# A change to a kernel

A Trainium2 kernel in Tile. Each change is traced through the code before it is run; then its result is given, and at the end why.

## The inputs

From the reference program:

~~~python
D_MODEL = 1024
BATCH = 1
SEQ = 2048
DEPTH = 1
GRID_W = 64
NA_W = D_MODEL // 2
NA_HEAD_DIM = 64
NA_HEADS = NA_W // NA_HEAD_DIM
NA_KH = 8
NA_KW = 16
ML_W = D_MODEL // 2
ML_HEADS = 4
ML_HEAD_DIM = ML_W // ML_HEADS
MIX_W = NA_W + ML_W
ML_CHUNK = 64
CONV_W = 5
EPS = 1e-6
IN_SPLITS = (NA_W,) * 4 + (ML_W,) * 5 + (ML_HEADS,) * 4
IN_W = 4 * NA_W + 5 * ML_W + 4 * ML_HEADS
kernel_name = 'hybrid_natten2d_bimlstm_block'
_drawn_inputs = setup_inputs
def setup_inputs(seed: int = 0) -> dict:
    key = jax.random.key(seed)
    ks = jax.random.split(key, 14)
    D = D_MODEL
    x = jax.random.normal(ks[0], (BATCH, SEQ, D), jnp.float32)
    c = jax.random.normal(ks[1], (BATCH, D), jnp.float32)
    w_ada = jax.random.normal(ks[2], (DEPTH, D, 3 * D), jnp.float32) * (0.5 * D ** -0.5)
    b_ada = jax.random.normal(ks[3], (DEPTH, 3 * D), jnp.float32) * 0.02
    norm_w = 1.0 + 0.1 * jax.random.normal(ks[4], (DEPTH, D), jnp.float32)
    w_in = jax.random.normal(ks[5], (DEPTH, D, IN_W), jnp.float32) * (D ** -0.5)
    n_main = 4 * NA_W + 5 * ML_W
    fgate_base = jnp.linspace(3.0, 6.0, ML_HEADS, dtype=jnp.float32)
    gk = jax.random.split(ks[6], 5)
    b_in = jnp.concatenate([
        0.02 * jax.random.normal(gk[0], (DEPTH, n_main), jnp.float32),
        0.1 * jax.random.normal(gk[1], (DEPTH, ML_HEADS), jnp.float32),
        fgate_base + 0.1 * jax.random.normal(gk[2], (DEPTH, ML_HEADS), jnp.float32),
        0.1 * jax.random.normal(gk[3], (DEPTH, ML_HEADS), jnp.float32),
        fgate_base + 0.1 * jax.random.normal(gk[4], (DEPTH, ML_HEADS), jnp.float32),
    ], axis=-1)
    conv_w = jax.random.normal(ks[7], (DEPTH, CONV_W, 2 * ML_W), jnp.float32) * (CONV_W ** -0.5)
    conv_b = 0.02 * jax.random.normal(ks[8], (DEPTH, 2 * ML_W), jnp.float32)
    rpb = 0.1 * jax.random.normal(ks[9], (DEPTH, NA_HEADS, 2 * NA_KH - 1, 2 * NA_KW - 1), jnp.float32)
    ml_norm_w = 1.0 + 0.1 * jax.random.normal(ks[10], (DEPTH, ML_W), jnp.float32)
    w_out = jax.random.normal(ks[11], (DEPTH, MIX_W, D), jnp.float32) * (MIX_W ** -0.5)
    final_norm_w = 1.0 + 0.1 * jax.random.normal(ks[12], (D,), jnp.float32)
    return {'x': x, 'c': c, 'w_ada': w_ada, 'b_ada': b_ada, 'norm_w': norm_w, 'w_in': w_in,
            'b_in': b_in, 'conv_w': conv_w, 'conv_b': conv_b, 'rpb': rpb, 'ml_norm_w': ml_norm_w,
            'w_out': w_out, 'final_norm_w': final_norm_w}
def setup_inputs(seed=0):
    import zlib
    import numpy as np
    out = dict(_drawn_inputs(seed))
    spreads = {}
    factors = {'b_ada': 3.871, 'norm_w': 2.874, 'conv_b': 49.926, 'rpb': 8.0, 'ml_norm_w': 3.844}
    for name, (base, spread) in spreads.items():
        noise = np.random.default_rng([zlib.crc32(name.encode()), seed]).standard_normal(out[name].shape)
        drawn = base * np.exp(spread * noise) if base else spread * noise
        out[name] = __import__('jax').numpy.asarray(drawn.astype(out[name].dtype))
    for name, factor in factors.items():
        out[name] = (out[name] * factor).astype(out[name].dtype)
    return out
~~~

## The kernel

This version passes the check below. Parts that the changes do not touch are left out, as marked.

~~~python
import itertools
from contextlib import ExitStack
import concourse.bass as bass
import concourse.tile as tile
from concourse import mybir
from concourse.masks import make_identity
F32 = mybir.dt.float32
F32R = mybir.dt.float32r
AF = mybir.ActivationFunctionType
ALU = mybir.AluOpType
PSUM = bass.MemoryType.PSUM
DRAM = bass.MemoryType.DRAM
P = 128
D = 1024
T = 2048
KT = D // P
NG = 4
GT = 512
GRID_W = 64
# ... lines 20 to 35 left out
PR_NR = [11, 15, 15, 12]
PR_T = [0, 1, 1, 2]
PC_C0 = [0, 8, 24, 40]
PC_NK = [24, 32, 32, 24]
# ... lines 40 to 47 left out
class Kernel:
    def __init__(self, tc, x, cT, w_ada, b_ada, norm_w, w_main, w_gate, b_col, b_row, b_gate, conv_w, conv_b,
# ... lines 50 to 52 left out
        self.w_main, self.w_gate, self.b_col, self.b_row = w_main, w_gate, b_col, b_row
# ... lines 54 to 57 left out
    def pool(self, stack, name, **kw):
        return stack.enter_context(self.tc.tile_pool(name=name, **kw))
    def defer(self, fn):
        self.deferred.append(fn)
# ... lines 62 to 73 left out
    def scratch(self):
# ... lines 75 to 78 left out
        self.d_zna = d.tile([16, P, 4, P], F32, name="d_zna")
        self.d_zml = d.tile([16, P, 4, P], F32, name="d_zml")
        self.d_qna = d.tile([2, 2, 16, P, 2, P], F32, name="d_qna")
        self.d_kna = d.tile([2, 512, T], F32, name="d_kna")
        self.d_mix = d.tile([16, P, 4, P], F32, name="d_mix")
        self.d_wo = d.tile([KT, P, D], F32, name="d_wo")
        self.d_fnw = d.tile([1, D], F32, name="d_fnw")
        self.d_gate = d.tile([1, D], F32, name="d_gate")
# ... lines 87 to 91 left out
    def constants(self):
# ... lines 93 to 103 left out
        self.gT = c.tile([P, KT], F32, name="gT")
        self.shT = c.tile([P, KT], F32, name="shT")
# ... lines 106 to 112 left out
    def phase1(self):
        nc, tc = self.nc, self.tc
        left = ExitStack()
        right = ExitStack()
        ht012 = self.pool(left, "ht012", bufs=1)
        self.hhi = [ht012.tile([P, KT, GT], F32R, name=f"hhi{g}") for g in range(3)]
        self.hlo = [ht012.tile([P, KT, GT], F32R, name=f"hlo{g}") for g in range(3)]
        self.gcols = self.pool(right, "gcols", bufs=1, side="right")
        wa = self.pool(right, "wa", bufs=1, side="right")
        self.raw = self.pool(right, "raw", bufs=1, side="right")
# ... lines 123 to 127 left out
        for nm, pl in (("a", wa), ("b", wb)):
            self.wslot.append(tuple(pl.tile([P, KT, 272 if nm == "a" else 256], F32R, name=f"w{part}_{nm}") for part in ("hi", "lo")))
# ... lines 130 to 136 left out
        self.pp = self.pool(ps1a, "pp", bufs=4, space=PSUM)
# ... lines 138 to 141 left out
        self.start(left)
# ... lines 143 to 151 left out
        self.phase1b(left, right)
# ... lines 153 to 155 left out
    def load_w(self, blk, slot, halves=(0, 1)):
        nc = self.nc
        hi, lo = self.wslot[slot]
        for half in halves:
            raw = self.raw.tile([P, 4, 256], F32, tag=f"raw{half}", name=f"raw_{blk}_{half}")
            nc.sync.dma_start(raw, self.w_main[blk, :, 4 * half : 4 * half + 4, :])
            ks = slice(4 * half, 4 * half + 4)
            nc.scalar.activation(hi[:, ks, :256], raw, AF.Copy)
            nc.gpsimd.tensor_tensor(lo[:, ks, :256], raw, hi[:, ks, :256].bitcast(F32), ALU.subtract)
    def start(self, left):
# ... lines 166 to 169 left out
        cact = ada.tile([P, KT], F32, name="cact")
        nc.sync.dma_start(cact, self.cT)
        nc.scalar.activation(cact, cact, AF.Silu)
        acc = ada.tile([P, 2 * D], F32, name="acc")
        bada = ada.tile([P, 24], F32, name="bada")
        nw = ada.tile([P, KT], F32, name="nw")
        xt = {}
        def load_x(tt):
            pool = early if tt // 4 == 2 else xp
            t = pool.tile([P, D], F32, tag="x", bufs=4, name=f"x_{tt}")
            nc.sync.dma_start(t, self.x[tt * P : (tt + 1) * P, :])
            xt[tt] = t
        def prep_x(tts):
# ... lines 183 to 185 left out
            for i, tt in enumerate(tts):
                junk = xp.tile([P, D], mybir.dt.bfloat16, tag="junk", bufs=1, name=f"junk_{tt}")
                nc.scalar.activation(junk, xt[tt], AF.Square, accum_out=ssq[:, i : i + 1])
            nc.vector.tensor_scalar(ssq, ssq, 1.0 / D, EPS, ALU.mult, ALU.add)
            self.rsqrt(xp, rst, ssq, f"x{tts[0]}", nc.gpsimd if tts[0] == 0 else None)
            for i, tt in enumerate(tts):
# ... lines 192 to 195 left out
        def ada_tile(part, q, kt):
            w = ada.tile([P, GT], F32, tag="wada", bufs=7, name=f"wada_{part}_{q}_{kt}")
            c0 = part * D + q * GT
            nc.sync.dma_start(w, self.w_ada[kt * P : (kt + 1) * P, c0 : c0 + GT])
            a = acc[:, c0 : c0 + GT]
# ... lines 201 to 219 left out
        def turned(k):
            tps[k] = self.tp.tile([P, GT], F32, tag="tp", name=f"tp_0_{k}")
            for tt in range(4):
                nc.tensor.transpose(tps[k][:, tt * P : (tt + 1) * P], xt[tt][:, k * P : (k + 1) * P], self.ident)
# ... lines 224 to 238 left out
        def make_h(tiles, k):
# ... lines 240 to 242 left out
            for j, tt in enumerate(tiles):
# ... lines 244 to 252 left out
        for kt in range(KT):
# ... lines 254 to 257 left out
        self.load_w(0, 0, (0,))
        rg = xp.tile([P, KT, 16], F32, name="rg")
# ... lines 260 to 263 left out
        for kt in range(KT):
            ada_tile(0, 0, kt)
        columns(1, 0)
        for k in range(3):
            turned(k)
        columns(0, 0)
        for kt in range(KT):
            ada_tile(1, 1, kt)
        self.load_w(0, 0, (1,))
        self.chain = iter(())
        first = self.vo_first(0)
        for k in range(4):
            first_h(k)
            if k == 0:
                turned(3)
        for k in range(4):
            if k:
                turned(k + 3)
# ... lines 282 to 284 left out
        for kt in range(KT):
            ada_tile(0, 1, kt)
            if kt >= 4:
                scaled(kt)
                if kt == 4:
                    turned(7)
# ... lines 291 to 294 left out
        for k in range(4, KT):
# ... lines 296 to 300 left out
        self.load_w(1, 1)
        self.small_loads()
        def next_h(tiles):
# ... lines 304 to 307 left out
            for k in range(0, KT, 2):
# ... lines 309 to 311 left out
        fills = self.table_fills()
        def fill(g):
            for _ in range(3 if g >= 2 else 0):
                next(fills, None)
        for g in range(NG):
# ... lines 317 to 326 left out
            if not nxt:
                self.load_w(2, 0)
# ... lines 329 to 331 left out
            if g == 1:
# ... lines 333 to 335 left out
                ht3 = self.pool(left, "ht3", bufs=1)
                self.hhi.append(ht3.tile([P, KT, GT], F32R, name="hhi3"))
                self.hlo.append(ht3.tile([P, KT, GT], F32R, name="hlo3"))
        for _ in fills:
            pass
        self.flush()
    def gate_row(self, pool):
        nc = self.nc
        cact = pool.tile([P, KT], F32, name="cact2")
        nc.sync.dma_start(cact, self.cT)
        nc.scalar.activation(cact, cact, AF.Silu)
        acc = pool.tile([P, D], F32, name="gsum")
        buf = [self.wide[:, :D], self.wide[:, D:]]
        def load(kt):
            nc.sync.dma_start(buf[kt % 2], self.w_ada[kt * P : (kt + 1) * P, 2 * D : 3 * D])
# ... lines 351 to 353 left out
        for kt in range(KT):
# ... lines 355 to 358 left out
            if kt + 2 < KT:
# ... lines 360 to 372 left out
    def mm3(self, ps, lhi, llo, rhi, rlo):
        nc = self.nc
        for k in range(KT):
            nc.tensor.matmul(ps, lhi(k), rhi(k), start=(k == 0), stop=False)
            nc.tensor.matmul(ps, lhi(k), rlo(k), start=False, stop=False)
            nc.tensor.matmul(ps, llo(k), rhi(k), start=False, stop=(k == KT - 1))
    def tok_tile(self, ps, slot, tt, width=256):
# ... lines 380 to 388 left out
    def ch_tile(self, ps, slot, sub, g, patch=False):
# ... lines 390 to 399 left out
    def nav_group(self, blk, slot, g):
        nc = self.nc
        c0 = (blk - 4) * 256
        st = self.stage_tile(f"stv_{blk}_{g}")
        for o in range(4):
            ps = self.pp.tile([P, GT], F32, tag="pp", name=f"pv_{blk}_{g}_{o}")
# ... lines 406 to 409 left out
        dst = self.d_vna[g * GT : (g + 1) * GT, c0 : c0 + 256].rearrange("(o p) c -> p o c", p=P)
# ... lines 411 to 413 left out
    def vo_first(self, g):
        hi, lo = self.wslot[0]
        self.firsts = [self.pp.tile([P, GT], F32, tag="pp", name=f"pvo_0_{4 * g + o}") for o in range(4)]
        for k in range(KT):
            for o, ps in enumerate(self.firsts):
                ts = slice(o * P, (o + 1) * P)
                a, b = self.hhi[g][:, k, ts], self.hlo[g][:, k, ts]
                for n, (m, w) in enumerate(((a, hi), (a, lo), (b, hi))):
                    self.nc.tensor.matmul(ps[:, :272], m, w[:, k, :], start=(k == 0 and n == 0), stop=(k == KT - 1 and n == 2))
            yield
    def vo_group(self, h, slot, g, first=None):
# ... lines 425 to 434 left out
                ps = self.pp.tile([P, GT], F32, tag="pp", name=f"pvo_{h}_{tt}")
# ... lines 436 to 455 left out
    def tables_columns(self, ct):
        nc = self.nc
        c0 = (0, 16, 48)[ct]
        k0 = (0, 8, 40)[ct]
        for i in range(16):
            c = c0 + i
# ... lines 462 to 488 left out
    def tok_blocks(self, chain_pool):
        self.wide = chain_pool.tile([P, 2 * D], F32, name="wide")
# ... lines 491 to 493 left out
        for n, blk in enumerate(order):
            self.load_w(blk + 1, (blk + 1) % 2)
# ... lines 496 to 507 left out
    def gate_chain(self, pool, gates):
        nc = self.nc
        rows_done = itertools.count()
        def new(name, shape=None):
# ... lines 512 to 515 left out
        def transposed(src, name):
            ps = self.sp.tile([P, GT], F32, tag="sp", name=f"ps_{name}")
            nc.tensor.transpose(ps[:, :P], src, self.ident)
            return ps[:, :P]
        gi, gf = new("gi"), new("gf")
# ... lines 521 to 524 left out
        i_r, f_r = new("i_r"), new("f_r")
# ... lines 526 to 528 left out
        a = new("absf")
# ... lines 530 to 532 left out
        lf = new("lf")
# ... lines 534 to 536 left out
        b, g, ml = new("b_r"), new("g_r"), new("ml_r")
# ... lines 538 to 546 left out
        ends = new("ends", (P, 2))
        for j, src in enumerate((b, ml)):
            nc.vector.tensor_copy(ends[fw, j : j + 1], src[fw, CH - 1 : CH])
            nc.vector.tensor_copy(ends[bw, j : j + 1], src[bw, 0:1])
# ... lines 551 to 554 left out
        line = lambda i, n: self.wide[0:1, i * CH : (i + n) * CH]
# ... lines 556 to 570 left out
        mlast = new("mlast", (1, 8, NC))
        nc.vector.tensor_sub(mlast, mnew, bl)
        dec = new("dec", (1, 8, NC))
# ... lines 574 to 584 left out
        mcol = new("mcol", (P, 2))
        nc.vector.tensor_copy(mcol, ps2[:, 0:2])
        nmlast = new("nmlast", (P, 1))
        nc.vector.tensor_scalar(nmlast, mcol[:, 1:2], -1.0, None, ALU.mult)
        yield
        m = new("m_r")
        nc.vector.tensor_scalar(m, ml, mcol[:, 0:1], None, ALU.max)
        mneg = new("mneg_r")
# ... lines 593 to 595 left out
        w_r, in_r, gu_r = new("w_r"), new("in_r"), new("gu_r")
# ... lines 597 to 602 left out
        for i, (name, src) in enumerate((("g", g), ("w", w_r), ("inter", in_r), ("guard", gu_r))):
            t = self.gtile[:, 1 + i].rearrange("p (d h c) -> p d h c", d=2, h=MH)
            nc.vector.tensor_copy(t.rearrange("p d h c -> p (d h c)"), transposed(src, f"c_{name}"))
            self.cols[name] = t
            yield
    def decays(self, pool, beside):
# ... lines 609 to 614 left out
        tiles = {}
        def load(n):
            h, gi = groups[n]
            flat = pool.tile([P, D], F32, tag=("wgate", "gacc")[n % 2], bufs=1, name=f"dec_{h}_{gi}")
            t = flat.rearrange("p (d c t) -> p d c t", d=2, c=4)
            for d in range(2):
                r = d * 64 + h * NC + 4 * gi
                src = self.d_mneg[r : r + 4].rearrange("r t -> (r t)").unsqueeze(0)
                nc.sync.dma_start(flat[:, d * 512 : (d + 1) * 512], src.broadcast_to([P, 512]))
# ... lines 624 to 627 left out
        for n, (h, gi) in enumerate(groups):
# ... lines 629 to 644 left out
    def gated_out(self, pool):
        nc = self.nc
        gate = pool.tile([P, D], F32, name="gate")
        nc.sync.dma_start(gate, self.d_gate.broadcast_to([P, D]))
        halves = [(k, slice(j * GT, (j + 1) * GT)) for k in range(KT) for j in range(2)]
# ... lines 650 to 657 left out
        for n, (k, cs) in enumerate(halves):
            raw = raws.pop(n)
            nc.vector.tensor_tensor(raw, raw, gate[:, cs], ALU.mult)
            nc.sync.dma_start(self.d_wo[k][:, cs], raw)
# ... lines 662 to 665 left out
    def conv_blocks(self, pool):
# ... lines 667 to 670 left out
        for i, (blk, kind, pair) in enumerate(order):
            slot = blk % 2
            if i + 1 < len(order):
                self.load_w(order[i + 1][0], (blk + 1) % 2)
# ... lines 675 to 679 left out
            for sub in range(2):
                ct = 2 * pair + sub
                bias = self.bcol[:, (12 if kind == "q" else 16) + ct : (13 if kind == "q" else 17) + ct]
                for g in range(NG):
                    ps = self.pp.tile([P, GT], F32, tag="pp", name=f"pc_{blk}_{sub}_{g}")
# ... lines 685 to 694 left out
                    steps.append(self.conv_group(pool, u, kind, ct, g))
# ... lines 696 to 702 left out
        self.flush()
    def conv_step(self, steps):
        for st in list(steps):
            if next(st, "end") == "end":
                steps.remove(st)
    def conv_group(self, pool, u, kind, ct, g):
        nc = self.nc
        yield
        acc = pool.tile([P, GT], F32, tag="acc", bufs=4, name=f"acc_{kind}_{ct}_{g}")
        cc = ct + (0 if kind == "q" else 4)
        for j in range(5):
            src, w = u[:, j : GT + j], self.cw[:, cc, j : j + 1]
            if j == 0:
                nc.vector.tensor_scalar(acc, src, w, None, ALU.mult)
            else:
                nc.vector.scalar_tensor_tensor(acc, src, w, acc, ALU.mult, ALU.add)
        nc.scalar.activation(acc, acc, AF.Silu, bias=self.cb[:, cc : cc + 1])
        yield
        j = 0 if kind == "q" else 1
        dst = self.d_ck[ct, 4 * g : 4 * g + 4, :, 385 + j * CH : 385 + (j + 1) * CH].rearrange("c p t -> p c t")
        nc.sync.dma_start(dst, acc.rearrange("p (c t) -> p c t", t=CH))
        yield
        if kind == "q":
            return
        ps = self.tp.tile([P, GT], F32, tag="tp", name=f"kt_{ct}_{g}")
        for o in range(4):
            nc.tensor.transpose(ps[:, o * P : (o + 1) * P], acc[:, o * CH : (o + 1) * CH], self.ident)
        st = self.stage_tile(f"stk_{ct}_{g}")[:, :, 0:128]
        nc.scalar.activation(st, ps.rearrange("p (a q) -> p a q", a=4), AF.Copy, scale=KSCALE)
        d2 = self.d_ck[ct, 4 * g : 4 * g + 4, :, 0:128].rearrange("o p c -> p o c")
        nc.sync.dma_start(d2, st)
# ... lines 734 to 740 stand in the diff
        hi, lo = self.wslot[0]
        cs = slice((i % 2) * P, (i % 2 + 1) * P)
        if s < 12:
            nc.scalar.activation(hi[:, :, cs], raw, AF.Copy)
            nc.gpsimd.tensor_tensor(lo[:, :, cs], raw, hi[:, :, cs].bitcast(F32), ALU.subtract)
        else:
            nc.scalar.activation(hi[:, :, cs], raw, AF.Copy, scale=-0.125)
            nc.vector.scalar_tensor_tensor(lo[:, :, cs], raw, -0.125, hi[:, :, cs].bitcast(F32), ALU.mult, ALU.subtract)
    def nq_gen(self):
        nc = self.nc
        whi, wlo = self.wslot[0]
        both, upper, lower = range(NG), (3, 2), (1, 0)
        turns = [(s, both) for s in (0, 1, 2, 3)] + [(s, upper) for s in (4, 5, 6, 7, 8, 9, 10, 11, 12, 14, 13, 15)]
        turns += [(s, lower) for s in (8, 9, 10, 11, 4, 5, 6, 7)]
        turns += [(15, (1, 0)), (14, (1, 0)), (13, (1,)), (12, (1, 0)), (13, (0,))]
        order = [(i, s, g) for i, (s, gs) in enumerate(turns) for g in gs]
        needs = [i for i, (s, gs) in enumerate(turns) if i == 1 or i > 1 and s != turns[i - 2][0]]
        raw = self.nq_load(needs[0], turns[needs[0]][0])
        late, parity = [], False
        for i, s, g in order:
            off = (i % 2) * P
            kind, ct = ("mz", "nz", "k", "q")[s // 4], s % 4
            patch = kind != "k"
            col = {"mz": 20, "nz": 8, "k": 4, "q": 0}[kind] + ct
            bias = self.bcol[:, col : col + 1]
            ps = self.pp.tile([P, GT], F32, tag="pp", name=f"pq_{s}_{g}")
            for k in range(KT):
                w1, w2 = whi[:, k, off : off + P], wlo[:, k, off : off + P]
                for n, (w, h) in enumerate(((w1, self.hhi), (w1, self.hlo), (w2, self.hhi))):
                    nc.tensor.matmul(patch_ps(ps) if patch else ps, w, self.htok(h, g, k, patch), start=(k == 0 and n == 0), stop=(k == KT - 1 and n == 2))
                    if k == 2 and n == 0:
# ... lines 772 to 775 left out
                    if k == 2 and n == 0:
                        if needs and needs[0] == i + 1:
                            needs.pop(0)
                            self.nq_split(*raw)
                            if needs:
                                raw = self.nq_load(needs[0], turns[needs[0]][0])
                    if k < KT - 1 or n < 2:
# ... lines 783 to 792 left out
            else:
                both = self.raw.tile([P, 1024], F32R, tag="raw1", name=f"qst_{s}_{g}")
            hv, lv = both[:, 0:512], both[:, 512:1024]
            if kind in ("mz", "nz"):
                hv = hv.bitcast(F32)
                nc.scalar.activation(hv, ps, AF.Silu, bias=bias)
                dst = (self.d_zna if kind == "nz" else self.d_zml)[4 * g : 4 * g + 4, :, ct].rearrange("a p q -> p a q")
                nc.scalar.dma_start(dst, hv.rearrange("p (a q) -> p a q", a=4))
                self.zdone.add((kind, ct, g))
            else:
                nc.scalar.activation(hv, ps, AF.Identity, bias=bias)
                nc.vector.scalar_tensor_tensor(lv, ps, bias, hv.bitcast(F32), ALU.add, ALU.subtract)
                for e, part in enumerate((hv, lv)):
                    src = part.bitcast(F32).rearrange("p (a q) -> p a q", a=4)
                    if kind == "q":
                        dst = self.d_qna[e, ct // 2, 4 * g : 4 * g + 4, :, ct % 2].rearrange("a p q -> p a q")
                    else:
                        dst = self.d_kna[e, ct * P : (ct + 1) * P, g * GT : (g + 1) * GT].rearrange("p (a q) -> p a q", a=4)
                    late.append((dst, src))
            if (s, g) in ((15, 3), (15, 2)):
                self.freed.append(g)
# ... lines 814 to 816 left out
    def pump(self, n):
        self.owed += n
        while self.owed >= 1:
            if next(self.fill, "end") == "end":
                self.left = 0
                if not self.queue:
                    self.owed = 0
                    return
                self.fill = self.queue.pop(0)
            else:
                self.owed -= 1
                self.left -= 1
    def phase1b(self, left, right):
# ... lines 830 to 834 left out
        self.pp = self.pool(pps, "pp2", bufs=2, space=PSUM)
        self.ms = self.pool(self.pss, "ms", bufs=1, space=PSUM)
        self.fill, self.left, self.queue = self.nq_gen(), 16 * NG * KT * 3, []
        self.freed, self.steps = [], 0
        self.owed = 0
# ... lines 840 to 849 left out
        self.pump(PUMP0)
        next(passes[0][1])
        for j, (steps, cur) in enumerate(passes):
# ... lines 853 to 859 left out
        self.stacks = [pps, right, left]
    def close(self):
        self.last_z()
        while self.norms or self.turns or self.ends or self.stores:
            self.close_step()
            self.pump(PUMP3)
# ... lines 866 to 869 left out
    def kk_jobs(self):
        flat = lambda t: t.rearrange("p a b -> p (a b)")
        self.kk = [flat(t) for g in (3, 2) for t in (self.hhi[g], self.hlo[g])]
        def load(ct, e):
            src = self.d_kna[e, ct * P : (ct + 1) * P, T // 2 :]
            self.nc.sync.dma_start(self.kk[ct][:, e * T + T // 2 : (e + 1) * T].bitcast(F32), src)
        return [[((3, 2)[ct // 2], lambda a=(ct, e): load(*a)) for e in range(2)] for ct in range(4)]
    def job(self, n=1):
        while n and self.jobs and (self.jobs[0][0] is None or self.jobs[0][0] in self.freed):
# ... lines 879 to 892 left out
    def ml_pass1(self, ml, h):
        nc = self.nc
        self.st = [[None] * NC for _ in range(2)]
        tiles, wvs = {}, {}
# ... lines 897 to 914 left out
        for i in range(NC - 1):
# ... lines 916 to 924 left out
            for d in range(2):
                c = i if d == 0 else NC - 1 - i
                n = c + 1 if d == 0 else c - 1
                new = ml.tile([P, 129], F32, tag=f"st{d}_{n}", name=f"st_{h}_{d}_{n}")
                if i == 0:
                    nc.vector.tensor_copy(new, dc[:, d, :129])
                else:
                    nc.vector.scalar_tensor_tensor(new, self.st[d][c], self.decay[:, d * 4 + h, c : c + 1], dc[:, d, :129], ALU.mult, ALU.add)
                self.st[d][n] = new
            self.pump(PUMP1)
            yield
    def ml_pass2(self, ml, h):
# ... lines 937 to 945 left out
        def load_z(gi):
            while ("mz", h, gi) not in self.zdone:
                self.pump(1)
            if h == MH - 1 and gi == NG - 1:
                t = self.p2.tile([P, 4, P], F32, tag="pt", bufs=4, name="zt_last")
            else:
                t = self.mle.tile([P, 4, CH], F32, tag="zt", bufs=1, name=f"zt_{h}_{gi}")
            nc.scalar.dma_start(t, self.d_zml[4 * gi : 4 * gi + 4, :, h].rearrange("a p q -> p a q"))
            zt[gi] = t
# ... lines 955 to 961 left out
        def combine(c):
# ... lines 963 to 965 left out
            dirs = [d for d in range(2) if st[d][c] is not None]
# ... lines 967 to 1008 left out
        def normalise(c):
# ... lines 1010 to 1012 left out
            if o == 0 and gi not in zt:
                load_z(gi)
            nc.scalar.activation(t, t, AF.Identity, bias=m[:, o : o + 1], scale=y[:, o : o + 1])
            self.turns.append(lambda: turn(c))
        def turn(c):
# ... lines 1018 to 1022 left out
            self.ends.append(lambda: end(c, ps))
        def end(c, ps):
# ... lines 1025 to 1027 left out
            if o == 3:
                src = zt[gi]
                out = self.d_mix[4 * gi : 4 * gi + 4, :, h].rearrange("a p q -> p a q")
                self.stores.append(lambda: nc.scalar.dma_start(out, src))
# ... lines 1032 to 1037 left out
        for c in range(NC):
# ... lines 1039 to 1045 left out
            self.pump(PUMP2 / 2)
# ... lines 1047 to 1049 left out
            self.pump(PUMP2 / 2)
            if c == NC - 1:
                moments(c)
                self.last_z = lambda: load_z(NG - 1)
# ... lines 1054 to 1069 left out
            nc.vector.tensor_tensor(y, y, t, ALU.mult)
            return
        for _ in range(3):
            eng.tensor_tensor(t, y, y, ALU.mult)
            eng.tensor_tensor(t, t, v, ALU.mult)
            eng.tensor_scalar(t, t, -0.5, 1.5, ALU.mult, ALU.add)
            eng.tensor_tensor(y, y, t, ALU.mult)
    def phase2(self):
        nc = self.nc
        flat = lambda t: t.rearrange("p a b -> p (a b)")
        kk = self.kk
        wohi = [flat(self.hhi[g])[:, k * D : (k + 1) * D] for g in (0, 1) for k in range(4)]
        wolo = [flat(self.hlo[g])[:, k * D : (k + 1) * D] for g in (0, 1) for k in range(4)]
        mixes = [flat(t) for t in self.wslot[0]]
        rgt = ExitStack()
        p = self.p2 = self.pool(rgt, "p2", bufs=1, side="right")
        few = self.mle
        patches = [4 * r + c for c in range(4) for r in ((3, 2, 1, 0) if c % 2 == 0 else (0, 1, 2, 3))]
        pos = {b: i for i, b in enumerate(patches)}
        b0, last_b = patches[0], patches[-1]
        after = dict(zip(patches, patches[1:]))
        geo = []
        for b in range(16):
            pr, pc = divmod(b, 4)
            nr, nkc = PR_NR[pr], PC_NK[pc]
            rpc = ROWS_PER_CHUNK[nr, nkc]
            nch = -(-nr // rpc)
            geo.append((pr, pc, nr, nkc, nr * nkc, rpc, nch))
        xg = self.x.rearrange("(r c) d -> r c d", c=GRID_W)
        og = self.out[0].rearrange("(r c) d -> r c d", c=GRID_W)
        vg = self.d_vna.rearrange("(r c) d -> r c d", c=GRID_W)
        L = {b: {} for b in range(16)}
# ... lines 1102 to 1107 stand in the diff
        units = []
        for b in patches:
            again = units and kind(b) == kind(units[-1][0])
            order = range(4) if not units or not (again == (units[-1][1] == 3)) else range(3, -1, -1)
            units += [(b, ct) for ct in order]
        NU = len(units)
        def load_q(i):
# ... lines 1115 to 1122 stand in the diff
                r0 = PR_R0[pr] + i * rpc
                key = (pc, r0) if nkc == 32 else (b, r0)
                if key not in chunks and most:
# ... lines 1126 to 1140 stand in the diff
        def load_m(b):
            nc.gpsimd.dma_start(mix_parts(b)[1][:, 4:, :].bitcast(F32), self.d_mix[b])
        def load_x(b):
            pr, pc = divmod(b, 4)
            src = xg[8 * pr : 8 * pr + 8, 16 * pc : 16 * pc + 16, :]
            if b == last_b:
                L[b]["x"] = [p.tile([P, 512], F32, tag="v", bufs=6, name=f"xr_{b}_{i}") for i in range(2)]
                for i, x in enumerate(L[b]["x"]):
                    nc.gpsimd.dma_start(x, src[:, :, 512 * i : 512 * i + 512])
                return
            x = flat(self.raw.tile([P, 4, 256], F32, tag=f"raw{pos[b] % 2}", name=f"xr_{b}"))
            nc.gpsimd.dma_start(x, src)
            L[b]["x"] = [x[:, 512 * i : 512 * i + 512] for i in range(2)]
            L[b]["row"] = x
        tabs = [[p.tile([P, 480], F32, name=f"tab{i}{j}") for j in range(2)] for i in range(2)]
        place, follows, user = [], {}, {}
        for u, (b, ct) in enumerate(units):
            same = [w for w in (u - 1, u - 3) if w >= 0 and units[w][1] == ct and units[w][0] != b and kind(units[w][0]) == kind(b)]
            place.append(place[same[0]] if same else (1 - place[u - 1] if u else 0))
            if not same:
                follows[user.get(place[u], -1 - place[u])] = u
            user[place[u]] = u
        def load_tab(u, j):
            b, ct = units[u]
            nk = geo[b][4]
            (nc.gpsimd if u < 2 else nc.sync).dma_start(tabs[place[u]][j][:, :nk], self.d_t[PR_T[b // 4]][PC_T[b % 4]][2 * ct + j])
        def load_w(k):
            (nc.gpsimd if k < 4 else nc.sync).dma_start(wolo[k].bitcast(F32), self.d_wo[k])
        self.lastload = load_w
        def split_w(k):
            nc.scalar.activation(wohi[k], wolo[k].bitcast(F32), AF.Copy)
            nc.vector.tensor_tensor(wolo[k], wolo[k].bitcast(F32), wohi[k].bitcast(F32), ALU.subtract)
        split, done = set(), []
        U = {}
        def scores(pair):
            made = {}
            for u in pair:
                b, ct = units[u]
                pr, pc, nr, nkc, nk, rpc, nch = geo[b]
                q, c = qs[(u // 2) % 3], ct % 2
                rs = slice(PR_R0[pr], PR_R0[pr] + nr)
                cs = slice(PC_C0[pc], PC_C0[pc] + nkc)
                keys = [kk[ct][:, e * T : (e + 1) * T].rearrange("p (r c) -> p r c", c=GRID_W)[:, rs, cs] for e in range(2)]
                made[u] = [pS.tile([P, 512], F32, tag="pS", name=f"pS_{u}_{j}")[:, :nk] for j in range(2)]
                for n, (e, f) in enumerate(((0, 0), (1, 0), (0, 1))):
                    for j, ps in enumerate(made[u]):
                        js = slice(j * HD, (j + 1) * HD)
                        o = ps.rearrange("p (r c) -> p r c", c=nkc)
                        nc.tensor.matmul(o, q[js, e, c, :], keys[f][js], start=(n == 0), stop=(n == 2))
            for u in pair:
                nk = geo[units[u][0]][4]
                pts = []
                sums = few.tile([P, 2], F32, tag="sums", bufs=3, name=f"sums_{u}")
                for j, ps in enumerate(made[u]):
# ... lines 1195 to 1198 left out
                    pts.append(pt)
# ... lines 1200 to 1202 left out
        def normalised(u):
            nk = geo[units[u][0]][4]
            pts, sums = U[u]
            nc.vector.reciprocal(sums, sums)
            for j in range(2):
                nc.vector.tensor_scalar(pts[j][:, :nk], pts[j][:, :nk], sums[:, j : j + 1], None, ALU.mult)
            U[u] = pts
        def turned(u, j):
            pr, pc, nr, nkc, nk, rpc, nch = geo[units[u][0]]
            cs = rpc * nkc
            ps = pT.tile([P, 4, P], F32, tag="pT", name=f"pT_{u}_{j}")
            for i in range(nch):
                nc.tensor.transpose(ps[:cs, i, :], U[u][j][:, i * cs : (i + 1) * cs], self.ident)
            t = p.tile([P, 4, P], F32, tag="pt", bufs=4, name=f"pt_{u}_{j}")
            nc.scalar.activation(t[:cs, :nch, :], ps[:cs, :nch, :], AF.Copy)
            U[u][j] = t
        def values(pair):
            po = pO.tile([P, 2, P], F32, tag="pO", name=f"pO_{pair[0]}")
            for u in pair:
                b, ct = units[u]
                nch = geo[b][6]
                pt = U.pop(u)
                for i in range(nch):
                    v, n = L[b]["v"][i]
                    for j in range(2):
                        h = 2 * ct + j
                        nc.tensor.matmul(po[j * HD : (j + 1) * HD, ct % 2, :], v[:n, h * HD : (h + 1) * HD], pt[j][:n, i, :], start=(i == 0), stop=(i == nch - 1))
            return po
        def gated(pair, po):
            b, ct = units[pair[0]]
            c0 = ct // 2 * 2
            z = zs[pos[b] % 2][:, c0 : c0 + 2, :]
            nc.vector.tensor_mul(z, po, z)
# ... lines 1236 to 1242 stand in the diff
            split.add((b, half))
            hi, lo = (part[:, 4 * half : 4 * half + 4, :] for part in mix_parts(b))
            nc.vector.tensor_tensor(lo, mix_source(b, half), hi.bitcast(F32), ALU.subtract)
        def outproj(b):
            lb = L[b]
            hi, lo = mix_parts(b)
            end = b not in after
            pieces = [slice(0, 512), slice(512, 768), slice(768, 1024)] if end else [slice(0, 512), slice(512, 1024)]
            ssq = few.tile([P, 4], F32, tag="var", bufs=2, name=f"fss_{b}")
            halves = ((4, 5, 6, 7), (0, 1), (2, 3)) if b == b0 else ((4, 5, 6, 7), (0, 1, 2, 3))
            parts = [(i, ks) for ks in halves for i in range(2)]
            if end:
                parts += [(2, ks) for ks in halves]
            nxt = after.get(after.get(b))
            ys = {}
            for i, ks in parts:
                cs = pieces[i]
                if i not in ys:
                    ys[i] = self.pp.tile([P, 512], F32, tag="pp", name=f"y_{b}_{i}")[:, : cs.stop - cs.start]
                y = ys[i]
                assert (b, ks[0] // 4) in split
                if ks[0] == 0 and i == 0 and nxt is not None:
                    load_m(nxt)
                for k in ks:
                    for n, (m, w) in enumerate(((hi, wohi), (hi, wolo), (lo, wohi))):
                        nc.tensor.matmul(y, m[:, k, :], w[k][:, cs], start=(k == 4 and n == 0), stop=(k == 3 and n == 2))
                        if k != 3 or n < 2:
                            yield
                if ks[-1] == 3:
                    x = lb["x"][cs.start // 512][:, cs.start % 512 : (cs.stop - 1) % 512 + 1]
                    nc.vector.tensor_add(x, x, y)
                    at = i + 3 - len(pieces)
                    square = lambda x=x, y=y, at=at: nc.scalar.activation(y, x, AF.Square, accum_out=ssq[:, at : at + 1])
                    if end:
                        square()
                    else:
                        self.squares.append(square)
                    if end and i == 1:
                        nc.vector.tensor_add(ssq[:, 1:2], ssq[:, 0:1], ssq[:, 1:2])
                        nc.vector.tensor_scalar(ssq[:, 1:2], ssq[:, 1:2], 1.0 / D, EPS, ALU.mult, ALU.add)
                    if end:
                        nc.gpsimd.tensor_tensor(x, x, fnw[0][:, cs].bitcast(F32), ALU.mult)
                yield
            L.pop(b)
            done.append(b)
            rst = few.tile([P, 1], F32, tag="rst", bufs=2, name=f"frs_{b}")
            var = few.tile([P, 1], F32, tag="fvar", bufs=2, name=f"fvar_{b}")
            pr, pc = divmod(b, 4)
            to = og[8 * pr : 8 * pr + 8, 16 * pc : 16 * pc + 16, :]
            def scale():
                if not end:
                    nc.vector.tensor_scalar(ssq[:, 1:2], ssq[:, 1:2], 1.0 / D, EPS, ALU.mult, ALU.add)
                nc.vector.scalar_tensor_tensor(var, ssq[:, 2:3], 1.0 / D, ssq[:, 1:2], ALU.mult, ALU.add)
                self.rsqrt(few, rst, var, f"f{b}")
                if end:
                    left, right = lb["x"]
                    nc.scalar.activation(left, left, AF.Copy, scale=rst)
                    nc.scalar.dma_start(to[:, :, : D // 2], left)
                    nc.vector.tensor_scalar(right, right, rst, None, ALU.mult)
                    nc.sync.dma_start(to[:, :, D // 2 :], right)
                else:
                    self.todo += [lambda: None, store]
            def store():
                x = lb["row"]
                nc.vector.scalar_tensor_tensor(x, x, rst, fnw[0].bitcast(F32), ALU.mult, ALU.mult)
                nc.gpsimd.dma_start(to, x)
                if nxt not in (None, last_b):
                    self.todo += [lambda: None, lambda: load_x(nxt)]
            if end:
                self.between.append(scale)
            else:
                self.squares.append(lambda: self.between.append(scale))
        for i in (0, 1):
            load_q(i)
            for j in range(2):
                load_tab(follows.pop(-1 - i), j) if j else load_tab(follows[-1 - i], j)
        self.close()
        pss = ExitStack()
        pS = self.pool(pss, "pS", bufs=4, space=PSUM)
        pT = self.pool(pss, "pT", bufs=1, space=PSUM)
        pO = self.pool(pss, "pO", bufs=1, space=PSUM)
        pbuf = [few.tile([P, 512], F32, tag=tag, bufs=bufs, name=f"pbuf_{i}") for i, (tag, bufs) in enumerate((("hm", 2), ("hm", 2), ("zt", 1)))]
        pbuf.append(p.tile([P, 512], F32, name="pbuf_3"))
        for t in pbuf:
# ... lines 1327 to 1341 stand in the diff
        }
        def loads(n):
            b, ct = units[n]
            i = n % 4
            nb = after.get(b)
            if b == last_b and i == 1:
                load_x(b)
            if nb is not None and i:
                load_v(nb, 1 if i < 3 else 4)
                if i == 2 and b != b0:
                    load_z(nb)
        self.flush()
        while self.left > 108 or self.jobs:
            self.pump(3)
            self.job()
            self.flush()
        self.between, self.squares = [], []
        def step():
            if self.between:
                self.between.pop(0)()
            self.step_todo()
# ... lines 1363 to 1368 stand in the diff
            if m:
                load_q(m + 2)
            if new:
                scores(new)
            if old:
                po = values(old)
            if new:
                normalised(new[0])
            if old:
# ... lines 1378 to 1417 stand in the diff
            while len(done) < len(patches):
                finish()
                while self.between:
                    self.between.pop(0)()
                while self.todo:
                    self.todo.pop(0)()
                self.pump(24)
            for fn in self.between + self.todo:
                fn()
        pss.close()
        rgt.close()
        for st in self.stacks:
            st.close()
def body(tc, *args):
    Kernel(tc, *args).run()
_INS = ['x', 'cT', 'w_ada', 'b_ada', 'norm_w', 'w_main', 'w_gate', 'b_col', 'b_row', 'b_gate', 'conv_w', 'conv_b', 'rpb', 'ml_w', 'w_out', 'fnw']
_OUTS = [((1, 2048, 1024), 'float32')]
def layout(inputs):
    import numpy as np
    a = {k: np.asarray(v) for k, v in inputs.items()}
    w_in = a["w_in"][0]
    b_in = a["b_in"][0]
    def cols(c0):
        return list(range(c0, c0 + 256))
    blocks = []
    for h in range(MH):
        blocks.append(list(range(ML_V + 128 * h, ML_V + 128 * h + 128)) + list(range(ML_O + 128 * h, ML_O + 128 * h + 128)))
# ... lines 1445 to 1457 stand in the diff
        "b_gate": a["b_ada"][0][None, 2 * D :],
        "conv_w": a["conv_w"][0].reshape(5, 8, P).transpose(2, 1, 0),
        "conv_b": a["conv_b"][0].reshape(8, P).T,
        "rpb": a["rpb"][0],
        "ml_w": a["ml_norm_w"][0].reshape(MH, P).T,
        "w_out": a["w_out"][0].reshape(KT, P, D).transpose(1, 0, 2),
        "fnw": a["final_norm_w"][None],
    }
    return {k: np.ascontiguousarray(v) for k, v in got.items()}
def kernel(**inputs):
    import numpy as _np
    import concourse.bacc as _bacc
    import concourse.tile as _tile
    from concourse import mybir as _mybir
    from concourse.bass_utils import run_bass_kernel_spmd as _run
    laid = layout(inputs)
    nc = _bacc.Bacc("TRN2", target_bir_lowering=False, num_devices=1)
    arrays, args = {}, []
    for name in _INS:
        a = laid[name]
        arrays[f"in_{name}_dram"] = a
        args.append(nc.dram_tensor(f"in_{name}_dram", a.shape, _mybir.dt.from_np(a.dtype), kind="ExternalInput").ap())
    for i, (shape, dtype) in enumerate(_OUTS):
        dt = _mybir.dt.from_np(_np.dtype(dtype))
        args.append(nc.dram_tensor(f"out_{i}_dram", shape, dt, kind="ExternalOutput").ap())
    with _tile.TileContext(nc) as tc:
        body(tc, *args)
    r = _run(nc, [arrays], core_ids=[0])
    return r.results[0]["out_0_dram"]
~~~

## The check

Each version is built for the chip and then run in the instruction-level simulator with its race detector on. The run must end, and the outputs must be finite and agree with the reference within bounds. A version can fail by a data race, a semaphore race, a deadlock, NaN or inf, wrong values, a read of memory that it has not written, or a refusal by the build. The simulator fills memory that was never written with NaN and refuses most reads of bytes that still belong to an earlier tile. Tile gives a tile its slot at its first write; tiles of one tag take their slots in the order in which the code first writes them, while other ready work may be reordered; a deadlock over slots is found when the kernel is built.

## Change 1, to the kernel above

~~~diff
--- before.py
+++ after.py
@@ -734,7 +734,8 @@
     def nq_load(self, i, s):
         nc = self.nc
         raw = self.raw.tile([P, 4, 256], F32, tag="raw0", name=f"rawq_{i}").rearrange("p a b -> p (a b)").rearrange("p (k c) -> p k c", k=KT)
-        nc.sync.dma_start(raw, self.w_main[10 + s // 2, :, :, (s % 2) * P : (s % 2 + 1) * P])
+        src = self.w_main[10 + s // 2].rearrange("p k c -> p (k c)")[:, (s % 2) * D : (s % 2 + 1) * D]
+        nc.sync.dma_start(raw, src.rearrange("p (k c) -> p k c", k=KT))
         return i, s, raw
     def nq_split(self, i, s, raw):
         nc = self.nc
@@ -1102,6 +1103,7 @@
         fnw = []
         qs = [p.tile([P, 2, 2, P], F32R, name=f"qs{i}") for i in range(3)]
         zs = [p.tile([P, 4, P], F32, name="zs"), self.gtile[:, 0:4]]
+        m0 = p.tile([P, 4, P], F32, name="m0")
         chunks = {}
         def kind(b):
             return PR_T[b // 4], PC_T[b % 4]
@@ -1115,8 +1117,8 @@
             if 2 * i >= NU:
                 return
             b, c0 = units[2 * i][0], min(units[2 * i][1], units[2 * i + 1][1])
-            (nc.gpsimd if i < 3 else nc.sync).dma_start(qs[i % 3].bitcast(F32), self.d_qna[:, c0 // 2, b].rearrange("e p c q -> p e c q"))
-        def load_v(b, most=4):
+            (nc.gpsimd, nc.gpsimd, nc.gpsimd, nc.sync)[min(i, 3)].dma_start(qs[i % 3].bitcast(F32), self.d_qna[:, c0 // 2, b].rearrange("e p c q -> p e c q"))
+        def load_v(b, most=4, queue=nc.gpsimd):
             pr, pc, nr, nkc, nk, rpc, nch = geo[b]
             up = pc % 2 == 0
             for i in reversed(range(nch)) if up else range(nch):
@@ -1126,15 +1128,15 @@
                     most -= 1
                     n = rpc if nkc == 32 else min(rpc, nr - i * rpc)
                     chunks[key] = p.tile([P, 512], F32, tag="v", bufs=6, name=f"v_{b}_{i}")
-                    nc.gpsimd.dma_start(chunks[key][: n * nkc, :], vg[r0 : r0 + n, PC_C0[pc] : PC_C0[pc] + nkc, :])
+                    queue.dma_start(chunks[key][: n * nkc, :], vg[r0 : r0 + n, PC_C0[pc] : PC_C0[pc] + nkc, :])
             L[b]["v"] = [
                 (chunks.get(((pc if nkc == 32 else b), PR_R0[pr] + i * rpc)), min(rpc, nr - i * rpc) * nkc) for i in range(nch)
             ]
         def load_fnw():
             fnw.append(self.qst.tile([P, 1032], F32R, tag="st", name="fnw")[:, :D])
             nc.sync.dma_start(fnw[0].bitcast(F32), self.d_fnw.broadcast_to([P, D]))
-        def load_z(b):
-            nc.gpsimd.dma_start(zs[pos[b] % 2], self.d_zna[b])
+        def load_z(b, queue=nc.gpsimd):
+            queue.dma_start(zs[pos[b] % 2], self.d_zna[b])
         def mix_parts(b):
             m = mixes[pos[b] % 2]
             return [m[:, i * D : (i + 1) * D].rearrange("p (c q) -> p c q", c=8) for i in range(2)]
@@ -1236,7 +1238,7 @@
         def mix_source(b, half):
             if half == 0:
                 return zs[pos[b] % 2]
-            return zs[1] if b == b0 else mix_parts(b)[1][:, 4:, :].bitcast(F32)
+            return m0 if b == b0 else mix_parts(b)[1][:, 4:, :].bitcast(F32)
         def mix_high(b, half):
             nc.scalar.activation(mix_parts(b)[0][:, 4 * half : 4 * half + 4, :], mix_source(b, half), AF.Copy)
         def mix_low(b, half):
@@ -1327,15 +1329,16 @@
             nc.vector.memset(t, 0.0)
         b1 = patches[1]
         extra = {
-            (0, 0): [lambda: nc.sync.dma_start(zs[1], self.d_mix[b0]), lambda: load_v(b0)],
-            (0, 1): [lambda: load_z(b0), lambda: load_q(2)],
-            (1, 2): [lambda: load_w(4), lambda: load_w(5), lambda: load_w(6), lambda: load_w(7)],
+            (0, -1): [lambda: load_v(b0), lambda: load_z(b0), lambda: load_q(2)],
+            (0, 2): [lambda: nc.sync.dma_start(m0, self.d_mix[b0]), lambda: load_z(b1)],
+            (1, 3): [lambda: load_w(4), lambda: load_w(5), lambda: load_w(6), lambda: load_w(7)],
             (2, 0): [lambda: split_w(4)],
-            (2, 1): [lambda: load_z(b1), lambda: split_w(5)],
+            (2, 1): [lambda: split_w(5)],
             (2, 2): [lambda: split_w(6), lambda: load_x(b0)],
             (2, 3): [lambda: split_w(7)],
-            (3, 0): [lambda: split_w(0)],
-            (3, 1): [lambda: split_w(1), lambda: load_m(b1)],
+            (3, -1): [lambda: load_m(b1)],
+            (3, 0): [lambda: mixed(b0, 0), lambda: split_w(0)],
+            (3, 1): [lambda: split_w(1)],
             (3, 2): [lambda: split_w(2), lambda: load_x(b1)],
             (3, 3): [lambda: split_w(3)],
             (4, 0): [load_fnw],
@@ -1363,6 +1366,11 @@
         def finish():
             while self.squares:
                 self.squares.pop(0)()
+        def mixed(b, half):
+            mix_high(b, half)
+            mix_low(b, half)
+            if half:
+                self.queue.append(outproj(b))
         def slot(m):
             new = (2 * m, 2 * m + 1) if 2 * m < NU else ()
             old = (2 * m - 2, 2 * m - 1) if m else ()
@@ -1378,40 +1386,33 @@
                 gated(old, po)
             if new:
                 normalised(new[1])
-            b = units[old[0]][0] if old and old[0] % 4 == 2 else None
-            def mixed(half):
-                if b is not None:
-                    mix_high(b, half)
-                    mix_low(b, half)
-                    if half:
-                        self.queue.append(outproj(b))
+            b = units[old[0]][0] if m > 2 and old[0] % 4 == 2 else None
             for n in new:
                 loads(n)
             if not new:
-                mixed(1)
-                mixed(0)
+                mixed(b, 1)
+                mixed(b, 0)
                 for _ in range(2):
                     self.pump(12)
                     finish()
                     step()
                 return
-            fills = [10, 9, 9, 8, 8] if m < 2 else [6, 5, 5, 4, 4]
-            self.pump(fills[0])
-            for n, (u, j) in enumerate([(u, j) for u in new for j in range(2)]):
-                turned(u, j)
-                if n % 2:
-                    step()
-                finish()
-                if n == 1:
-                    if m == 2:
-                        self.pump(max(0, self.left) + 1)
-                        self.owed = 0
-                    mixed(1)
-                if n == 2:
-                    mixed(0)
+            fills = [8, 7, 7, 7, 7] if m < 3 else [6, 5, 5, 4, 4]
+            for n in range(-1, 4):
+                if n >= 0:
+                    turned(new[n // 2], n % 2)
+                    if n % 2:
+                        step()
+                    finish()
+                    if n in (1, 2) and b is not None:
+                        mixed(b, n % 2)
                 for fn in extra.pop((m, n), ()):
                     fn()
                 self.pump(fills[n + 1])
+            if m == 2:
+                self.pump(max(0, self.left) + 1)
+                self.owed = 0
+                mixed(b0, 1)
         with self.tc.manual_schedule():
             for m in range(NU // 2 + 1):
                 slot(m)
@@ -1445,13 +1446,16 @@
     for base in (NA_V, ML_K, ML_Q, ML_Z, NA_Z, NA_K, NA_Q):
         blocks += [cols(base), cols(base + 256)]
     w3 = w_in.reshape(KT, P, -1).transpose(1, 0, 2)
+    def block(n):
+        w = w3[:, :, blocks[n]]
+        return w if n < 10 else w.reshape(P, KT, 2, P).transpose(0, 2, 1, 3).reshape(P, KT, 2 * P)
     got = {
         "x": a["x"][0],
         "cT": a["c"][0].reshape(KT, P).T,
         "w_ada": a["w_ada"][0],
         "b_ada": a["b_ada"][0].reshape(24, P).T,
         "norm_w": a["norm_w"][0].reshape(KT, P).T,
-        "w_main": np.stack([w3[:, :, b] for b in blocks]),
+        "w_main": np.stack([block(n) for n in range(len(blocks))]),
         "w_gate": w3[:, :, GATES:],
         "b_col": np.concatenate([b_in[s : s + 512].reshape(4, P).T for s in (NA_Q, NA_K, NA_Z, ML_Q, ML_K, ML_Z)], axis=1),
         "b_row": np.concatenate([b_in[b] for b in blocks[:6]] + [b_in[GATES:]])[None],
~~~

### Trace

1. The hunks, in order.
 - `nq_load`: the `w_main` source is now a flat half, `[(s % 2) * D : (s % 2 + 1) * D]`. The destination is still tag `raw0`.
 - `m0`: a new [P,4,P] F32 tile in `p2`, 2048 bytes per partition.
 - `load_q`, `load_v`, `load_z`: queue arguments only.
 - `mix_source`: half 1 of `b0` reads `m0`, not `zs[1]`.
 - `extra`: `load_v(b0)`, `load_z(b0)` and `load_q(2)` go to (0,-1). The `m0` load and `load_z(b1)` go to (0,2). `load_w(4..7)` goes to (1,3), `load_m(b1)` to (3,-1), and `mixed(b0, 0)` to (3,0).
 - `mixed` becomes an outer function. `slot` runs n from -1 to 3, uses smaller fills, takes `b` only for `m > 2`, and ends m = 2 with the drain and `mixed(b0, 1)`.
 - `layout`: `block(n)` permutes blocks 10 and up.

2. Layout and `nq_load`. For n >= 10, [P,8,256] becomes [P,8,2,128], then [P,2,8,128], then back to [P,8,256]. Each partition's 2048 values are therefore half 0 with all k (1024), then half 1. The load takes 1024 values at offset 0 or 1024 and views them as (k, 128), so k and c match. Blocks 0-3 are the head blocks, 4-9 are NA_V, ML_K and ML_Q, and 10-17 are ML_Z, NA_Z, NA_K and NA_Q. `nq_load` reads 10 + s // 2, with s from 0 to 15, which is 10 to 17. The printed `load_w` callers use the head, `nav` and conv blocks, below 10. The layout agrees on both sides.

3. Queue arguments. `(nc.gpsimd, nc.gpsimd, nc.gpsimd, nc.sync)[min(i, 3)]` gives gpsimd for i < 3 and sync otherwise, as before. The defaults of `load_v` and `load_z` are gpsimd too. Nothing moves here.

4. Order of patches and units. `patches` begins 12, 8, 4, 0, so `b0` = 12, `b1` = 8, and pos[4] = 2. Rows 3 and 2 have `PR_T` 2 and 1, so the kinds of 12 and 8 differ; 8 and 4 share one. Orders: 12 takes ct 0..3; for 8, again is False and the last ct is 3, so 0..3; for 4, again is True, so 3..0. Units 0-3 are patch 12, units 4-7 patch 8, and units 8-11 patch 4.

5. Does `load_w(4..7)` overwrite `hlo[1]` while `nq_gen` still needs it? The phase starts with `left` at most 108. The final tiles are (13,1), (12,1), (12,0) and (13,0), so (12,1), the last with g = 1, ends at `left` 48. New slot 0 pumps 8+7+7+7+7 = 36. Slot 1 pumps 8+7+7+7 = 29 before the (1,3) entry. That leaves 108 - 65 = 43, below 48, so every g = 1 matmul has been emitted. Tile then orders the DMA behind those reads. The margin of 5 closes it.

6. Does `load_q(4)` at m = 2 read `d_qna` too early? Units 8 and 9 have ct 3 and 2, hence s = 14 and 15 with g = 1, whose matmuls ended before `left` 96. `load_q(5)` at m = 3 needs s = 12 and 13 with g = 1. Those ran before the drain at the end of m = 2. The `late` emission lies in omitted lines; its printed position is matmul 7 of a following tile, long past for these.

7. Are the z loads early? `load_z(b0)` needs g = 3 and `load_z(b1)` g = 2 of s = 4..7. These are in the `upper` turns, emitted long before `left` reaches 108. `load_z(b1)` at (0,2) fills `zs[1]`, the gate tile. `mix_source` no longer uses that for `b0`, and `gated` first reads it for patch 8 at m = 3. This is fine.

8. Who writes `m0` before its read? The sync DMA from `d_mix[b0]` at (0,2) does, and `mixed(b0, 1)` reads it at the end of slot 2. All [P,4,P] are written. The SBUF total cannot be formed from the printed lines; growth is 2 KiB.

9. Weights against mixes. `mixes` lies in `wslot[0]`, which `nq_gen` reads. The drain `self.pump(max(0, self.left) + 1)` comes before `mixed(b0, 1)`, and `load_m(b1)` follows in slot 3. No conflict arises.

10. Does `mixed(b0, 0)` at (3,0) still find patch 12 in `zs[0]`? `mix_source(b0, 0)` returns `zs[pos[b] % 2]`, that is `zs[0]`. `gated` writes it at m = 1 (units 0 and 1, channels 0-1) and m = 2 (units 2 and 3, channels 2-3). The result must survive until slot 3's n = 0.

11. Slot 3 by hand: `new` = (6, 7), `old` = (4, 5). After `normalised(new[1])`, the code runs `for n in new: loads(n)`, before the loop that pops `extra`. `loads(6)`: b = 8, i = 6 % 4 = 2, nb = after[8] = 4. The line `if i == 2 and b != b0: load_z(nb)` holds, since 8 is not 12. `load_z(4)` writes `zs[pos[4] % 2]` = `zs[0]` from `d_zna[4]`. Only afterwards does (3,0) run `mix_high(b0, 0)` and `mix_low(b0, 0)`.

12. Could Tile's tracking save the value? It orders the mix reads behind the DMA, the last writer in program order. So the reads get patch 4's bare silu z, on any timing. The removed code called `mixed(0)` at m = 2, n = 2, ahead of slot 3's load. For later patches mixing falls at even m, while `load_z` falls at odd m, so only `b0` is hit.

13. Does anything stop the run earlier? `mixed(b0, 0)` adds (12, 0) to `split` after 6 pumped steps. `outproj(b0)` asks for half 0 only after two parts of 12 matmuls. The assertion holds and the data stays finite.

14. Weighing. The certain fault is the overwritten `zs[0]`: for 128 tokens, half the mix channels carry another patch's z with no attention factor. There is no race, because the tile accesses are ordered, and no NaN, because `d_zna[4]` was written. The only competing doubt is 2 KiB of space. The forecast is finite output with wrong values in patch 12.

Verdict before the run: it gives wrong values (chance of passing: 4 in 100).

### Result

The version deadlocked.

~~~text
DeadlockException: Deadlock detected!
Tile y_8_0_10951 (needed by I-10952, InstMatmult from kernel.py::1270) is waiting for a slot of tag 'pp' of pool 'pp2' (bufs=2); all of that tag's slots are held by y_12_0_10712, y_12_1_10743.
If the tiles on a line above must be live at the same time, raise bufs= for their tag or give some of them another tag.
  line 1487, in kernel: with _tile.TileContext(nc) as tc:
~~~

## Trying a fix

`y_8_0` needs one of the two `pp` slots, held by `y_12_0` and `y_12_1` until their deferred squares. `outproj(12)` yields 52 times; yield 46 queues the square of `y_12_0`. With `mixed(b0, 1)` at the end of m = 2, slots 3 and 4 pump 24 each: 48. Slot 5's n = -1 `pump(6)` reaches 53, the first `y_8_0` matmul, before any `finish()`. The transposes of `turned` queue behind it on TensorE, their ScalarE copy waits for them, and the square stands behind that copy. The former start, 13 pumps earlier, had `finish()` between. A repair must emit squares before the n = -1 pump. The overwritten `zs[0]` of step 11 is mended too: `mixed(b0, 0)` belongs before slot 3's `load_z(4)`.

~~~diff
--- before.py
+++ after.py
@@ -1338,5 +1338,5 @@
             (2, 3): [lambda: split_w(7)],
             (3, -1): [lambda: load_m(b1)],
-            (3, 0): [lambda: mixed(b0, 0), lambda: split_w(0)],
+            (3, 0): [lambda: split_w(0)],
             (3, 1): [lambda: split_w(1)],
             (3, 2): [lambda: split_w(2), lambda: load_x(b1)],
@@ -1399,4 +1399,5 @@
                 return
             fills = [8, 7, 7, 7, 7] if m < 3 else [6, 5, 5, 4, 4]
+            finish()
             for n in range(-1, 4):
                 if n >= 0:
@@ -1414,4 +1415,5 @@
                 self.owed = 0
                 mixed(b0, 1)
+                mixed(b0, 0)
         with self.tc.manual_schedule():
             for m in range(NU // 2 + 1):
~~~

Every in-slot pump from slot 3 on now has a `finish()` before it and is at most 6 long, while yield 46 to call 53 spans 8; later patches span 14. So no `y` tile waits for a square behind dependent copies. Both `b0` halves are mixed after the drain and after `gated` at m = 2, before `load_z(4)`. What remains open is the 2 KiB of `m0` and any slot cycle in omitted lines; both look unlikely. Chance of passing: 86 in 100.

The patched version gave wrong values.

~~~text
output 0 (1, 2048, 1024): relative error 9.180e-02 (under 2e-2 is asked for); farthest at (0, 638, 998): -7.40428352355957 for -1.1760927438735962
~~~

### A second try, on top of the first

The deadlock is gone, and a second fault that it hid shows. Token 638 is row 9, column 62: patch 7, position 13 in `patches`; channel 998 belongs to its second piece. `outproj(12)` takes 52 yields and each later patch 50, so position 13 ends at pump 52 + 13 * 50 = 702. Slots 3 to 31 pump 29 * 24 = 696. Slot 32 then runs `mixed(b, 1)` and `mixed(b, 0)` for patch 15, position 15, into the same `mixes[1]`, six calls too early: the last k = 2 and k = 3 matmuls of patch 7 read patch 15's mix. The start that change 1 moved to the end of m = 2 lost the 13 pumps that had made it 709. The repair restores them ahead of that mixing; earlier slots keep order.

~~~diff
--- before.py
+++ after.py
@@ -1391,4 +1391,6 @@
                 loads(n)
             if not new:
+                self.pump(12)
+                finish()
                 mixed(b, 1)
                 mixed(b, 0)
~~~

The added pump brings the count to 708, past 702, so patch 7's matmuls precede patch 15's writes and the tile tracking keeps that order. Position 14 starts at 703, after the square of yield 690 was emitted; the one of 702 follows at `finish()`, before 716. Position 15 is due at 753 and is queued by then. For position 14, `mixed` falls at 659, after 652. The remaining risk is another order fault in omitted lines. Chance of passing: 91 in 100.

The patched version passed the check.

The passing run shows that the added `finish()` calls and the added `pump(12)` together satisfy the check; it was not on a chip. It shows the `zs[0]` move harmless but does not test it alone. The patch removes the deadlock and the early write to `mixes[1]`. The counts take it that the left-out lines, `step_todo` among them, pump nothing. It gives up the place of `mixed(b0, 0)` in slot 3, and patch 15's mixing now follows 12 more pumped steps. In the first forecast, "at most 6 long" is false for slot 32, where `pump(12)` runs twice, and the first try put no `finish()` in that slot ahead of the first one. "A repair must emit squares before the n = -1 pump" is too strict, since the old start met the rule as well. In the second try, "each later patch 50" is false for the last patch: its three pieces make 75 yields, which does not touch the counts up to 753. "The repair restores them" is not exact either: it gives back 12 of the 13 pumps, hence 708 and not 709.

## Why change 1 failed

Two rules decide the case. The tag `pp` has two slots, given by first writes in code order, so the square that frees a slot must not stand on its engine behind work that depends on the matmul waiting for that slot. This comes from the stated check, the message and the order on each engine that `self.tc.manual_schedule()` keeps. Before the change, `outproj(b0)` was queued at n = 1 of slot 2, so 13 + 24 + 6 + 5 = 48 steps were done when slot 4's n = 1 called `finish()`, between 46 and 53.

The second rule is that tile tracking orders accesses as the program emits them. It protects a value only if its reader is emitted before the next writer. Positions 13 and 15 share `mixes[1]`, and each patch between the first and the last takes 50 steps against 48 pumped, so `outproj` falls further behind with every patch. The old start left 709 steps pumped before slot 32's mixing, where 702 are needed: a margin of 7, which the move of 13 used up. Wrong and finite values at a token of patch 7 fit this.

On a chip. The build stops while the instructions are being ordered, so no program exists and nothing reaches a chip.

The trace in hindsight. Step 13 went wrong. It asked whether anything stops the run earlier and tested only `assert (b, ks[0] // 4) in split`; it never counted the two `pp` slots against `finish()`. Step 1 recorded that the n = -1 trip exists, but no step noticed that `if n >= 0:` skips `finish()` there. Step 14 carried the error on: "The only competing doubt is 2 KiB of space" and the forecast of finite output are false, since the build stops first.

Step 9 holds for the weights that `nq_gen` reads, but its "No conflict arises" covers no more than those. It did not follow the later patches, which share each of the two mix tiles, to the last slot.

Step 1's "smaller fills" is wrong for slot 2, which rises from 24 to 36.

The wrong values of steps 10 to 12 follow from the printed order, but no run shows them: the deadlock came first, and the first try had already moved `mixed(b0, 0)` to the end of slot 2. The wrong values that a run did show came from the last slot. The patched version keeps that move.

To carry over. When a change moves the start of a generator or the pump counts under a manual schedule, count its yields to the next tile of a full tag, and check that the deferred instruction which frees a slot does not stand on its engine behind work that depends on that step. Being emitted later is not a fault by itself: in the passing version the closing `pump(24)` reaches step 753 before `finish()` emits the square of step 740, and no dependent copy stands between them. Count on to the last slot as well, and check that each generator has emitted its last read of a shared buffer before the next writer is emitted.
